# A change to a kernel

A Trainium2 kernel in Tile. Each change is traced through the code before it is run; then its result is given, and at the end why.

## The inputs

From the reference program:

~~~python
D_MODEL = 2048
BATCH = 1
SEQ = 256
DEPTH = 2
GRID_W = 64
CTX_LEN = 256
N_MIXERS = 3
EXPAND = 2
D_BRANCH = EXPAND * D_MODEL
FNET_GROUPS = 16
FNET_GROUP_DIM = D_BRANCH // FNET_GROUPS
ATTN_HEAD_DIM = 64
ATTN_Q_HEADS = D_BRANCH // ATTN_HEAD_DIM
ATTN_KV_HEADS = 8
ATTN_GROUP = ATTN_Q_HEADS // ATTN_KV_HEADS
WINDOW = 128
ATTN_BLOCK = 128
ROPE_BASE = 10000.0
GMLP_CHUNK = 128
GMLP_GROUPS = 16
GMLP_GROUP_DIM = D_BRANCH // GMLP_GROUPS
EPS = 1e-6
NEG_INF = -1e30
kernel_name = 'hybrid_fnet_swa_gmlp_prefix_dit'
_drawn_inputs = setup_inputs
def setup_inputs(seed: int = 0) -> dict:
    key = jax.random.key(seed)
    ks = jax.random.split(key, 18)
    n_of = [len(range(m, DEPTH, N_MIXERS)) for m in range(N_MIXERS)]
    kvw2 = 2 * ATTN_KV_HEADS * ATTN_HEAD_DIM
    def nrm(k, shape, s):
        return jax.random.normal(k, shape, jnp.float32) * s
    return {
        'x': nrm(ks[0], (BATCH, SEQ, D_MODEL), 1.0),
        'c': nrm(ks[1], (BATCH, D_MODEL), 1.0),
        'ctx': nrm(ks[2], (BATCH, CTX_LEN, D_MODEL), 1.0),
        'c_ctx': nrm(ks[3], (D_MODEL,), 1.0),
        'norm_g': 1.0 + nrm(ks[4], (DEPTH, D_MODEL), 0.02),
        'ada_w': nrm(ks[5], (DEPTH, D_MODEL, 3 * D_MODEL), 0.5 * D_MODEL ** -0.5),
        'ada_b': nrm(ks[6], (DEPTH, 3 * D_MODEL), 0.02),
        'w_out': nrm(ks[7], (DEPTH, D_BRANCH, D_MODEL), D_BRANCH ** -0.5),
        'fnet_w_in': nrm(ks[8], (n_of[0], D_MODEL, 2 * D_BRANCH), D_MODEL ** -0.5),
        'fnet_w_mix': nrm(ks[9], (n_of[0], FNET_GROUPS, FNET_GROUP_DIM, FNET_GROUP_DIM), FNET_GROUP_DIM ** -0.5),
        'attn_w_in': nrm(ks[10], (n_of[1], D_MODEL, 2 * D_BRANCH + kvw2), D_MODEL ** -0.5),
        'attn_sink': nrm(ks[11], (n_of[1], ATTN_Q_HEADS), 0.5),
        'gmlp_w_in': nrm(ks[12], (n_of[2], D_MODEL, 3 * D_BRANCH), D_MODEL ** -0.5),
        'gmlp_w_s': nrm(ks[13], (n_of[2], GMLP_GROUPS, GMLP_CHUNK, GMLP_CHUNK), GMLP_CHUNK ** -0.5),
        'gmlp_b_s': 1.0 + nrm(ks[14], (n_of[2], GMLP_GROUPS, GMLP_CHUNK), 0.02),
        'gmlp_ln_g': 1.0 + nrm(ks[15], (n_of[2], D_BRANCH), 0.02),
        'gmlp_ln_b': nrm(ks[16], (n_of[2], D_BRANCH), 0.02),
        'final_g': 1.0 + nrm(ks[17], (D_MODEL,), 0.02),
    }
def setup_inputs(seed=0):
    import zlib
    import numpy as np
    out = dict(_drawn_inputs(seed))
    spreads = {}
    factors = {'ctx': 4.084, 'norm_g': 8.0, 'ada_b': 4.499, 'attn_sink': 8.0, 'final_g': 2.823}
    for name, (base, spread) in spreads.items():
        noise = np.random.default_rng([zlib.crc32(name.encode()), seed]).standard_normal(out[name].shape)
        drawn = base * np.exp(spread * noise) if base else spread * noise
        out[name] = __import__('jax').numpy.asarray(drawn.astype(out[name].dtype))
    for name, factor in factors.items():
        out[name] = (out[name] * factor).astype(out[name].dtype)
    return out
~~~

## The kernel

This version passes the check below. Parts that the changes do not touch are left out, as marked.

~~~python
from contextlib import ExitStack, nullcontext
import numpy as np
import concourse.bass as bass
import concourse.tile as tile
from concourse import mybir
from concourse._compat import with_exitstack
from concourse.masks import make_identity
F32 = mybir.dt.float32
F32R = mybir.dt.float32r
AF = mybir.ActivationFunctionType
ALU = mybir.AluOpType
AX = mybir.AxisListType
P = 128
D = 2048
KT = D // P
DB = 4096
NB = DB // P
N = 256
# ... lines 19 to 23 left out
def tile_dit(ctx: ExitStack, tc: tile.TileContext, a: dict, out: bass.AP):
    nc = tc.nc
    V, S, PE, GP = nc.vector, nc.scalar, nc.tensor, nc.gpsimd
    const = ctx.enter_context(tc.tile_pool(name="const", bufs=1))
    rawp = ctx.enter_context(tc.tile_pool(name="raw", bufs=3))
    wsp = ctx.enter_context(tc.tile_pool(name="ws", bufs=6))
    actp = ctx.enter_context(tc.tile_pool(name="act", bufs=20))
    pp = ctx.enter_context(tc.tile_pool(name="ps", bufs=8, space=bass.MemoryType.PSUM))
    dram = ctx.enter_context(tc.tile_pool(name="dram", bufs=1, space=bass.MemoryType.DRAM))
    def psum():
        return pp.tile([P, 512], F32, tag="ps", name="ps")
    def raw(src, q=None):
        t = rawp.tile([P, D], F32, tag="raw", name="raw")
# ... lines 37 to 40 left out
    def act(dt=F32):
        return actp.tile([P, 512], dt, tag="act", name="act")
# ... lines 43 to 46 left out
    def split(h, l, src):
        S.copy(h, src)
        V.tensor_tensor(l, src, h.bitcast(F32), op=ALU.subtract)
# ... lines 50 to 59 left out
    def mm3(o, wh, wl, xh, xl, start, stop):
        PE.matmul(o, wh, xh, start=start, stop=False)
        PE.matmul(o, wh, xl, start=False, stop=False)
        return PE.matmul(o, wl, xh, start=False, stop=stop).ins
    epsd = const.tile([P, 1], F32, name="epsd")
    GP.memset(epsd, EPS)
    def root(r, v, t, src, bias=None, between=lambda: None):
# ... lines 67 to 71 left out
        V.tensor_tensor(t, r, r, op=ALU.mult)
        V.scalar_tensor_tensor(t, t, -0.5, v, op0=ALU.mult, op1=ALU.mult)
        return first, V.scalar_tensor_tensor(r, t, 1.5, r, op0=ALU.add, op1=ALU.mult).ins
# ... lines 75 to 140 left out
    sx = sta.enter_context(tc.tile_pool(name="sx", reuse_waits="tile", bufs=1))
    zd = [dram.tile([P, 512], F32, name=f"zd{b}") for b in range(NE)]
    wu0 = []
    with tc.tile_pool(name="st", reuse_waits="tile", bufs=1, side="right") as st, ExitStack() as sts:
# ... lines 145 to 156 left out
                t = rawp.tile([P, D], F32, tag="raw", name="raw")
# ... lines 158 to 177 left out
        for t in range(4):
            xn.append(sx.tile([P, D], F32, tag="xn", name="xn", bufs=4))
# ... lines 180 to 233 left out
        def turn_x(s, kps):
            o = {kp: psum() for kp in kps}
            for tt in range(2):
                for kp in kps:
                    for kk in range(2):
                        pe_end[0] = PE.transpose(o[kp][:, kk * N + tt * P : kk * N + (tt + 1) * P], xn[2 * s + tt][:, (2 * kp + kk) * P : (2 * kp + kk + 1) * P], ident).ins
            return o
        def copy_x(s, kp, o):
            xT[kp][s] = hxt() if kp < 4 else act()
            if kp % 2:
                S.copy(xT[kp][s], o)
# ... lines 245 to 250 left out
        def ada(*ns):
            with pinned():
                for n in ns:
# ... lines 254 to 258 left out
                    t = adat.pop(n)
                    for j in range(4):
                        pe_end[0] = PE.matmul(oa[which][j * 32 : (j + 1) * 32, :], c32[:, kg * 4 + j, :], t[:, j * 512 : (j + 1) * 512], start=kg == 0, stop=kg == 3).ins
                    if kg == 3:
                        rows.append((i, which, rows_of(which)))
        rows = []
        def rows_of(which):
            r = st.tile([P, 512], F32, tag="rows", name="rows")
            S.copy(r, oa.pop(which))
            return r
        def turn():
            i, which, r = rows.pop(0)
            o2 = psum()
            with pinned():
                for j in range(4):
                    pe_end[0] = PE.transpose(o2[:, j * P : (j + 1) * P], r[:, j * P : (j + 1) * P], ident).ins
            kq = slice(i * 4, i * 4 + 4)
            dst = gs0 if which else sh0
            mod = st.tile([P, 4, 2], F32, tag="mod", name="mod")
            V.tensor_reduce(mod, o2.rearrange("p (j r c) -> p j c r", j=4, r=4)[:, :, 0:2, :], axis=AX.X, op=ALU.add)
            V.tensor_tensor(dst[:, kq], mod, adab[:, 0, which, kq], op=ALU.add)
            if which:
                V.scalar_tensor_tensor(dst[:, kq], dst[:, kq], 1.0, ng[:, 0, kq], op0=ALU.add, op1=ALU.mult)
            else:
                V.tensor_scalar(sh16[:, kq], dst[:, kq], 16.0, None, op0=ALU.mult)
# ... lines 284 to 294 left out
        def z_split(i, t):
            h, l = ((wf if i % 2 else ws)(n, F32R) for n in ("wh", "wl"))
            split(h, l, t)
            return h, l
        def z_w(i, t, half):
            p = z_split(i, t[half])
            if half == 0:
                q = z_split(i, t[2])
                zb[i] = [tuple(x[:, b * 512 : (b + 1) * 512] for x in q) for b in range(NE - 4)]
            for j in (2 * half, 2 * half + 1):
# ... lines 305 to 311 left out
        def z_x(k):
            h, l = (ext(F32R), ext(F32R)) if k else (hxt(F32R), hxt(F32R))
            for s in range(2):
                q = slice(s * N, (s + 1) * N)
                t = xT[k // 2][s][:, (k % 2) * N : (k % 2 + 1) * N]
                V.scalar_tensor_tensor(t, t, gs0[:, k, s : s + 1], r_bc[:, q], op0=ALU.mult, op1=ALU.mult)
                S.activation(h[:, q], t, AF.Identity, bias=sh0[:, k, s : s + 1])
                z_l[k] = V.scalar_tensor_tensor(l[:, q], t, sh0[:, k, s : s + 1], h[:, q].bitcast(F32), op0=ALU.add, op1=ALU.subtract).ins
            zx[k] = (h, l)
        def z_step(k, bs=range(NE)):
            if not zo:
                zo.extend(psum() for _ in range(NE))
            with pinned():
                for b in bs:
                    pe_end[0] = mm3(zo[b], *zw[k][b], *zx[k], k == 0, k == KT - 1)
            if NE - 1 in bs:
                zx.pop(k)
        def hx_prep(k):
            i, kk = k // 2, k % 2
            h, l = h_tile(k), h_tile(k)
            for s in range(2):
                q = slice(s * N, (s + 1) * N)
                rw = rawx[i][s][:, kk * N : (kk + 1) * N]
                S.activation(h[:, q], rw, AF.Copy, scale=gs0[:, k, s : s + 1])
                V.scalar_tensor_tensor(l[:, q], rw, gs0[:, k, s : s + 1], h[:, q].bitcast(F32), op0=ALU.mult, op1=ALU.subtract)
            h, l = (x.rearrange("p (s j) -> p s j", s=2) for x in (h, l))
            with tc.issue_after(z_l[min(k + 1, k // 4 * 4 + 3)]):
                for s in range(2):
                    V.scalar_tensor_tensor(f0[:, k, s : s + 1], rawx[i][s][:, kk * N : kk * N + 1], gs0[:, k, s : s + 1], sh16[:, k, s : s + 1], op0=ALU.mult, op1=ALU.add)
                V.tensor_copy(h[:, :, 0], f0[:, k, :])
                V.tensor_tensor(l[:, :, 0], f0[:, k, :], h[:, :, 0].bitcast(F32), op=ALU.subtract)
            hx.append((h, l))
# ... lines 344 to 409 left out
        extp.append(sts.enter_context(tc.tile_pool(name="extp", reuse_waits="tile", bufs=10, side="right")))
        r3.append(sts.enter_context(tc.tile_pool(name="raw3", reuse_waits="tile", bufs=1, side="right")))
# ... lines 412 to 415 left out
        for i in range(4):
            for j in range(4):
# ... lines 418 to 436 left out
                if i == 2 and j == 2:
                    cst = wsp.tile([P, 4, P], F32, tag="ws", name="cst")
                    nc.gpsimd.dma_start(cst, a["cst"])
                    split(ch, cl, cst)
# ... lines 441 to 455 left out
    for i in range(2):
        t = act(F32R).rearrange("p (k c) -> p k c", c=64)
        split(t[:, :, 0:32], t[:, :, 32:64], wsr[:, i * 256 : (i + 1) * 256].rearrange("p (k c) -> p k c", c=32))
        sphl.append(t)
    ua = us.enter_context(tc.tile_pool(name="ua", reuse_waits="tile", bufs=2))
    def load_m(g):
# ... lines 462 to 466 left out
        V.tensor_tensor(mt[:, 0], m[:, 0], m[:, 1], op=ALU.add)
        V.tensor_tensor(mt[:, 1], m[:, 0], m[:, 1], op=ALU.subtract)
        split(mh, lr, mt)
        o = psum()
        mm3(o[:, 0:GD], ch[:, 0, :], cl[:, 0, :], mh[:, 0, :], lr[:, 0, :], True, False)
        PE.matmul(o[:, 0:GD], ch[:, 2, :], mh[:, 1, :], start=False, stop=False)
        PE.matmul(o[:, 0:GD], ch[:, 2, :], lr[:, 1, :], start=False, stop=True)
        mm3(o[:, GD : 2 * GD], ch[:, 1, :], cl[:, 1, :], mh[:, 1, :], lr[:, 1, :], True, True)
        o2 = psum()
        PE.matmul(o2[0:96, 0:GD], ch[:, 3, 0:96], mh[:, 0, :], start=True, stop=False)
        PE.matmul(o2[0:96, 0:GD], ch[:, 3, 0:96], lr[:, 0, :], start=False, stop=True)
        pqh = ua.tile([P, 512], F32R, tag="pqh", name="pqh")
        pql = ua.tile([P, 512], F32R, tag="pql", name="pql")
        split(pqh, pql, o)
        sp = ua.tile([96, GD], F32R, tag="sp", name="sp")
        S.activation(sp, o2[0:96, 0:GD], AF.Copy, scale=mk[:, g : g + 1])
        V.scalar_tensor_tensor(sp[64:96, :], o2[64:96, 0:GD], mk[64:96, g : g + 1], sp[64:96, :].bitcast(F32), op0=ALU.mult, op1=ALU.subtract)
        return pqh, pql, sp
    parts = (("m", 128, 256), ("p", 0, 130))
    fd = [dram.tile([P, 512], F32, name=f"fd{b}") for b in range(NB)]
    rawu = us.enter_context(tc.tile_pool(name="rawu", reuse_waits="tile", bufs=1))
    up = us.enter_context(tc.tile_pool(name="up", reuse_waits="tile", bufs=2))
    asp = up.tile([96, 2, 130], F32R, name="asp", bufs=1)
    for g in range(G):
        w = load_u(g) if g else wu0
        if g == 0:
            am = []
            for i in range(2):
                mh = up.tile([P, 2, P], F32R, name=f"mh{i}", bufs=1)
                ml = up.tile([P, 2, P], F32R, name=f"ml{i}", bufs=1)
                for z in (mh, ml):
                    for s in range(2):
                        S.activation(z[:, s], ident, AF.Copy, scale=0.0)
                am.append((mh, ml))
# ... lines 501 to 503 left out
        def part(xs, ks=range(KT)):
            for nm, c0, c1 in xs:
                if nm not in oa:
                    oa[nm] = psum()[0:127, 0 : 2 * (c1 - c0)].rearrange("p (s j) -> p s j", s=2)
            for k in ks:
                for nm, c0, c1 in xs:
                    wh, wl = w[k // 8][nm]
                    h, l = hx[k]
                    mm3(oa[nm], wh[:, k % 8, :], wl[:, k % 8, :], h[:, :, c0:c1], l[:, :, c0:c1], k == 0, k == KT - 1)
        if g < G - 1:
            part(parts[:1])
        else:
            mix()
            part(parts)
        if g == 0:
            o2 = psum()[0:64, 0:260].rearrange("p (s j) -> p s j", s=2)
            for k in range(KT):
                for x_ in hx[k]:
                    sp_end = PE.matmul(o2, sphl[k // 8][:, k % 8], x_[:, :, 0:130], start=k == 0 and x_ is hx[k][0], stop=k == KT - 1 and x_ is hx[k][1]).ins
            osl = up.tile([32, 2, 130], F32, name="osl", bufs=1)
            S.copy(osl, o2[32:64])
            osp = up.tile([32, 2, 130], F32, name="osp", bufs=1)
            V.tensor_tensor(osp, o2[0:32], osl, op=ALU.add)
            S.copy(asp[0:32], osp)
            S.copy(asp[64:96], osp)
            V.tensor_tensor(asp[32:64], osp, asp[0:32].bitcast(F32), op=ALU.subtract)
# ... lines 530 to 532 left out
        split(mh[0:127, :, 1:128], ml[0:127, :, 1:128], oa["m"][:, :, 1:128])
        if g < G - 1:
            if g:
                mix()
            part(parts[1:])
        ph = up.tile([127, 2, 130], F32R, tag="aph", name="aph")
        pl = up.tile([127, 2, 130], F32R, tag="apl", name="apl")
        split(ph, pl, oa["p"])
        def mix(g=g, mh=mh, ml=ml, ph=ph, pl=pl, pqh=pqh, pql=pql, sp=sp):
            for db in range(2):
# ... lines 543 to 546 left out
                mm3(gv, pqh[0:127, q2], pql[0:127, q2], mh[0:127], ml[0:127], True, True)
                gc = psum()
                gcv = gc[:, 0:260].rearrange("p (s j) -> p s j", s=2)
                PE.matmul(gcv, sp[:, q], asp, start=True, stop=False)
                mm3(gcv, pqh[0:127, q], pql[0:127, q], ph, pl, False, True)
                gsb = up.tile([P, 2, P], F32, tag="gsb", name="gsb")
                S.copy(gsb, gv)
                ft = up.tile([P, 2, N], F32, tag="ft", name="ft")
                V.tensor_tensor(ft[:, :, 0:128], gcv[:, :, 0:128], gsb, op=ALU.subtract)
                V.tensor_tensor(ft[:, :, 129:256], gcv[:, :, 1:128], gsb[:, :, 1:128], op=ALU.add)
                S.copy(ft[:, :, 128:129], gcv[:, :, 128:129])
# ... lines 558 to 561 left out
    def ada_done(i):
        layer, which, dst = ((0, 2, gt0), (1, 1, gs1), (1, 0, sh1), (1, 2, gt1))[i]
        ns = dst.shape[-1]
        V.tensor_tensor(dst, acc[:, i, 0, :, 0:ns], acc[:, i, 1, :, 0:ns], op=ALU.add)
        V.tensor_tensor(dst, dst, adab[:, layer, which, :, 0:ns], op=ALU.add)
        if (layer, which) == (1, 1):
            V.scalar_tensor_tensor(dst, dst, 1.0, ng[:, 1], op0=ALU.add, op1=ALU.mult)
    def ada_jobs():
        for pieces in ((0,), (1, 2, 3)):
            for kh in range(2):
# ... lines 572 to 576 left out
                for i in pieces:
                    for fg in range(8):
                        w = raw(a["adw"][i, kh, fg])
                        for f in range(2):
                            wf = w[:, f * 1024 : (f + 1) * 1024]
                            for s in range(2 if i < 3 else 1):
                                V.tensor_tensor_reduce(junk if s == 0 and i < 3 else wf, wf, cb[:, s], 1.0, 0.0, ALU.mult, ALU.add, acc[:, i, kh, fg * 2 + f, s : s + 1])
# ... lines 584 to 591 left out
    acc = adat.tile([P, 4, 2, KT, 2], F32, name="acc")
    with tc.tile_pool(name="yp", reuse_waits="tile", bufs=32) as ypool:
        ys = []
        for b in range(NB):
            y = ypool.tile([P, 512], F32, tag="y", name="y")
            ys.append(y)
        hs = []
        hs_end = [None] * 3
        def make_hs(k):
# ... lines 601 to 603 left out
            for s in range(2):
                q = slice(s * N, (s + 1) * N)
                t = xt[:, q]
                V.scalar_tensor_tensor(t, t, gs0[:, k, s : s + 1], r_bc[:, q], op0=ALU.mult, op1=ALU.mult)
                hs_end[1] = S.activation(h[:, q], t, AF.Identity, bias=sh0[:, k, s : s + 1]).ins
                hs_end[0] = V.scalar_tensor_tensor(l[:, q], t, sh0[:, k, s : s + 1], h[:, q].bitcast(F32), op0=ALU.add, op1=ALU.subtract).ins
            hs.append((h, l))
        with tc.tile_pool(name="zp", reuse_waits="tile", bufs=2) as zp:
            def z_out(b, o):
# ... lines 613 to 615 left out
                V.tensor_tensor(y, y, z, op=ALU.mult)
# ... lines 617 to 621 left out
            for kg in range(4):
                wr = rawp.tile([P, D], F32, tag="raw", name="raw")
                last_dma[0] = nc.sync.dma_start(wr.rearrange("p (b c) -> p b c", b=4), a["wz"][NE - 4 : NE, :, kg * 512 : (kg + 1) * 512].rearrange("b p c -> p b c")).ins
                w = []
                for i in range(2):
                    make_hs(kg * 4 + i * 2)
                    with tc.issue_after(hs_end[0]) if kg else nullcontext(), tc.issue_after(hs_end[1]) if kg else nullcontext():
                        w.append(half_split(wr, i))
                    make_hs(kg * 4 + i * 2 + 1)
                for j in range(4):
                    k = kg * 4 + j
                    for b in range(4):
                        wh, wl = w[b // 2]
                        q = slice((b % 2) * 512 + j * P, (b % 2) * 512 + (j + 1) * P)
                        mm3(o4[b], wh[:, q], wl[:, q], hs[k][0], hs[k][1], k == 0, k == KT - 1)
# ... lines 637 to 641 left out
            for b in range(NE):
# ... lines 643 to 645 left out
                V.tensor_tensor(ys[b], ys[b], z, op=ALU.mult)
            for b in range(NE + 4, NB):
# ... lines 648 to 651 left out
                for k in range(KT):
                    wh, wl = w[k // 8]
                    q = slice((k % 8) * P, (k % 8 + 1) * P)
                    mm3(o, wh[:, q], wl[:, q], hs[k][0], hs[k][1], k == 0, k == KT - 1)
# ... lines 656 to 658 left out
        def y_split0(i):
            for j in range(2):
                h, l = hxt(F32R), hxt(F32R)
                split(h, l, ys[i % 16 * 2 + j])
                yy[i, j] = (h, l)
        def evac0(k, o):
            t = xin.pop(0)
            for s in range(2):
                q = slice(s * N, (s + 1) * N)
                e = V.scalar_tensor_tensor(t[:, q], o[:, q], gt0[:, k, s : s + 1], t[:, q], op0=ALU.mult, op1=ALU.add).ins
            x1.append(t)
# ... lines 670 to 672 left out
            if k in (13, 14):
                late.append(t2)
            elif 0 < k < 15:
                V.tensor_tensor(sqs[0], sqs[0], t2, op=ALU.add)
            else:
                sqs.append(t2)
            if k == 15:
                with tc.issue_after(e):
                    for t2 in late:
                        add_end[0] = V.tensor_tensor(sqs[0], sqs[0], t2, op=ALU.add).ins
# ... lines 683 to 686 left out
        for i in range(32):
# ... lines 688 to 693 left out
            if kg >= 12:
                for k in range(sw * 8 + (kg - 12) * 2, sw * 8 + (kg - 12) * 2 + 2):
                    t = act()
                    nc.gpsimd.dma_start(t, a["xT"][:, k, :])
                    xin.append(t)
            for _ in range(ada_rate.get(i, 1)):
                next(ada)
            if i == 31:
                kv_raw = raw(a["wkv"][0])
                kv_h = wsp.tile([P, 1024], F32R, tag="ws", name="wh")
                kv_l = wsp.tile([P, 1024], F32R, tag="ws", name="wl")
                kv_w.append(S.copy(kv_h, kv_raw[:, 0:1024]).ins)
            if i == 24:
                S.activation(junk[:, 0:1], epsd, AF.Sqrt)
            edge = kg in (0, 15)
            for j, b in [(j, b) for b in range(8) for j in range(2)] if edge else [(j, b) for j in range(2) for b in range(8)]:
                q = slice(b * P, (b + 1) * P)
                mm3(o[b], w[j][0][:, q], w[j][1][:, q], *yy[i, j], kg + j == 0, kg * 2 + j == NB - 1)
                if kg == 15 and j == 1:
# ... lines 713 to 719 stand in the diff
            p_end[0] = PE.transpose(o[:, j * P : (j + 1) * P], x1[c * 4 + j][:, tb * P : (tb + 1) * P], ident).ins
        turned.append((tb, c, o))
    def x1_out(tb, c, o):
        t = act()
        S.copy(t, o)
        nc.scalar.dma_start(x1d[tb, :, c * 512 : (c + 1) * 512], t)
    p_end, turned = [None], []
    o = psum()
    p_end[0] = PE.transpose(o[0:KT, 0:P], gt1.rearrange("p k s -> p (k s)"), ident).ins
    gr = const.tile([KT, P], F32, name="gr")
    with tc.issue_after(sq_end[0]):
        S.copy(gr, o[0:KT, 0:P])
    nc.gpsimd.dma_start(gated.rearrange("o (k p) -> (o k) p", p=P), gr)
    for c in range(2):
        with tc.issue_after(p_end[0]):
            for tb in range(2):
                x1_turn(tb, c)
    with tc.issue_after(sq_end[0]):
        for _ in range(2):
            x1_out(*turned.pop(0))
    o = psum()
    for i in (1, 0):
        for t in range(4):
            with tc.issue_after(p_end[0]):
                p_end[0] = PE.matmul(o[:, t * 64 : (t + 1) * 64], sqs[i][:, t * P : (t + 1) * P], ones[:, 0:1].broadcast_to([P, 64]), start=i == 1 and t == 0, stop=i == 0 and t == 3).ins
    qr, qv, qt = (const.tile([P, 4], F32, name=f"q{n}") for n in "rvt")
    with tc.issue_after(add_end[0]):
        add_end[0] = V.tensor_tensor(kv_l, kv_raw[:, 0:1024], kv_h.bitcast(F32), op=ALU.subtract).ins
    with tc.issue_after(add_end[0]):
        rooted, q_end = root(qr, qv, qt, o.rearrange("p (t c) -> p t c", c=64)[:, 0:4, 0])
    with tc.issue_after(rooted):
        for _ in range(2):
            x1_out(*turned.pop(0))
    with tc.issue_after(p_end[0]):
        for tb in range(2):
# ... lines 755 to 757 left out
    for s in range(2):
        o = psum()[:, 0:N]
        for t in range(2):
            with tc.issue_after(p_end[0]):
                p_end[0] = PE.matmul(o[:, t * P : (t + 1) * P], qr[:, 2 * s + t : 2 * s + t + 1].broadcast_to([P, P]), ident, start=True, stop=True).ins
        spread = S.copy(r_bc1[:, s * N : (s + 1) * N], o).ins
        rows1.append(o)
    with tc.issue_after(p_end[0]):
        for tb in range(2):
# ... lines 767 to 773 left out
    V.tensor_scalar(nsink, sink, -1.0, None, op0=ALU.mult)
    def roped(dst, src, tb, pool, tag="rt", eng=V):
        t2 = pool.tile([P, 512], F32, tag=tag, name="rt")
        sv = src.rearrange("p (h d) -> p h d", d=64)
        eng.tensor_tensor(dst.rearrange("p (h d) -> p h d", d=64), sv, rope[:, 0, tb, :].unsqueeze(1).broadcast_to([P, 8, 64]), op=ALU.mult)
        s4 = src.rearrange("p (h a t i) -> p h a t i", a=2, t=2, i=16)
        t4 = t2.rearrange("p (h a t i) -> p h a t i", a=2, t=2, i=16)
        sn = rope[:, 1, tb, :].rearrange("p (a t i) -> p a t i", a=2, t=2)
        for t in range(2):
            eng.tensor_tensor(t4[:, :, :, t, :], s4[:, :, :, 1 - t, :], sn[:, :, t, :].unsqueeze(1).broadcast_to([P, 8, 2, 16]), op=ALU.mult)
        eng.tensor_tensor(dst, dst, t2, op=ALU.add)
    with tc.tile_pool(name="h1", reuse_waits="tile", bufs=16) as h1p:
        hx1 = []
        kT = []
        with tc.tile_pool(name="kvp", reuse_waits="tile", bufs=2) as kvp:
            hc1 = []
            for k in range(KT):
                hx = h1p.tile([P, 512], F32R, tag="h1", name="h1")
                hc = kvp.tile([P, 512], F32R, tag="h1c", name="h1c", bufs=16)
                t = kvp.tile([P, 512], F32, tag="ht", name="ht")
                for s, h in ((0, hx), (1, hc)):
                    q = slice(s * N, (s + 1) * N)
                    V.scalar_tensor_tensor(t[:, q], x1[k][:, q], gs1[:, k, s : s + 1], r_bc1[:, q] if k else rows1[s], op0=ALU.mult, op1=ALU.mult)
                    hx_act = S.activation(h[:, 0:N], t[:, q], AF.Identity, bias=sh1[:, k, s : s + 1]).ins
                    hx_end = V.scalar_tensor_tensor(h[:, N : 2 * N], t[:, q], sh1[:, k, s : s + 1], h[:, 0:N].bitcast(F32), op0=ALU.add, op1=ALU.subtract).ins
                if k == 0:
                    hx_first = (hx_end, hx_act)
                    with tc.issue_after(hx_act):
                        while turned:
                            x1_out(*turned.pop(0))
                hx1.append(hx)
                hc1.append(hc)
            o = [[psum() for _ in range(2)] for _ in range(4)]
            for kg in range(8):
                w = [(kv_h, kv_l)] if kg == 0 else ws_split(raw(a["wkv"][kg]))
                for j in range(2):
                    k = kg * 2 + j
                    if k == 1:
                        with tc.issue_after(hx_first[0]), tc.issue_after(hx_first[1]):
                            w.append(half_split(kv_raw, 1))
                    wh, wl = w[j]
                    for tb in range(4):
                        h = (hx1, hc1)[tb // 2][k]
                        c = (tb % 2) * P
                        for kv in range(2):
                            q = slice(kv * 512, (kv + 1) * 512)
# ... lines 820 to 832 stand in the diff
                else:
                    S.copy(t, o[tb][0])
                kr.append(t)
            for hp in range(4):
                o = psum()
                for tb in range(4):
                    PE.transpose(o[:, tb * P : (tb + 1) * P], kr[tb][:, hp * P : (hp + 1) * P], ident)
                t = act()
                S.copy(t, o)
                kT.append(t)
        y1 = []
        raw1, fin = [None], []
        oA, curw, kg1, yh = [], [None], [0], []
        with tc.tile_pool(name="at", reuse_waits="tile", bufs=2) as at:
            kk_hold = []
            kk, qq, obs, szs = {}, {}, {}, {}
# ... lines 849 to 855 left out
            def y_split(k):
# ... lines 857 to 860 left out
                split(t[:, 0:N], t[:, N : 2 * N], y1[k // 2][:, (k % 2) * N : (k % 2 + 1) * N])
                yh.append(t)
            def o1_step(k, os_, wh, wl):
                while len(yh) <= min(k + (6 if k < 12 else 2), NB - 1) and (len(yh) < 20 or fin):
                    y_split(len(yh))
                for tb in range(2):
                    mm3(os_[tb], yh[k][:, tb * P : (tb + 1) * P], yh[k][:, N + tb * P : N + (tb + 1) * P], wh, wl, k == 0, k == NB - 1)
            now, posts, rests, turns = [-1], [], [], {}
            def prep_kk(hk):
                kkh = at.tile([P, 512], F32R, tag="kkh", name="kkh")
                kkl = at.tile([P, 512], F32R, tag="kkl", name="kkl")
                b = (hk % 2) * 64
                src = kT[hk // 2][b : b + 64, :]
                with tc.issue_after(kk_hold[0]) if hk < 2 else nullcontext():
                    for c in (0, 64):
                        S.copy(kkh[c : c + 64, :], src)
                for c in (0, 64):
                    (GP if hk else V).tensor_tensor(kkl[c : c + 64, :], src, kkh[b : b + 64, :].bitcast(F32), op=ALU.subtract)
                kk[hk] = (kkh, kkl)
            def finish_q(hk, oq):
                qr = []
                for tb in range(2):
                    t = act()
                    if hk == 0:
                        roped(t, oq[tb], tb, actp, "act")
                    else:
                        t0 = act()
                        S.copy(t0, oq[tb])
                        roped(t, t0, tb, actp, "act", GP)
                    qr.append(t)
                if now[0] < 0:
                    prep_kk(hk)
                    for p2 in range(2):
                        defer.append(lambda p2=p2: q_cast(hk, p2, q_turn(p2, qr)))
                else:
                    posts.append((now[0] + 2, lambda: prep_kk(hk)))
                    for p2 in range(2):
                        turns[now[0] + 3 + p2] = lambda p2=p2: (hk, p2, q_turn(p2, qr))
            def q_turn(p2, qr):
                o = psum()
                for pr in range(2):
                    for tb in range(2):
                        c = (p2 * 2 + pr) * P
# ... lines 904 to 911 stand in the diff
                    V.tensor_tensor(qa[64:128, :], o[0:64, :], qa[0:64, :].bitcast(F32), op=ALU.subtract)
                    V.tensor_tensor(qb[0:64, :], o[64:128, :], qb[64:128, :].bitcast(F32), op=ALU.subtract)
                qq[hk, p2] = (qa, qb)
                second(low)
            def units():
                order = [("q", 0)]
                for hk in range(8):
                    if hk < 7:
                        order.append(("q", hk + 1))
                    order += [("z", b) for b in range(hk * 4, hk * 4 + 4)]
                for kind, n in order:
                    if kind == "q":
                        oq = []
                        for kg in range(4):
                            for i in range(2):
                                yield kind, n, kg * 2 + i, oq
# ... lines 928 to 935 left out
            pos = [0]
            def prep(u):
# ... lines 938 to 942 left out
                src = (kind, n, i // 2)
                if src not in raws1:
                    raws1[src] = raw(a["wq"][n, i // 2] if kind == "q" else a["wz1"][n])
                return half_split(raws1[src], i % 2)
            ready = {}
            def w_cast(n):
                if n >= len(ulist) or n in ready:
                    return
                kind, b, i, _ = ulist[n]
                if kind == "o":
                    if i:
                        ready[n] = ready[n - 1]
                        return
                    if b % 2 == 0:
                        raw1[0] = raw(a["wo1a"][b // 2])
                    t, i = raw1[0], b % 2
                    kg1[0] = b + 1
                else:
                    src = (kind, b, i // 2)
                    if src not in raws1:
                        raws1[src] = raw(a["wq"][b, i // 2] if kind == "q" else a["wz1"][b])
                    t, i = raws1[src], i % 2
                h = ws("wh", F32R)
                cast[0] = S.copy(h, t[:, i * 1024 : (i + 1) * 1024]).ins
                ready[n] = [h, None, t[:, i * 1024 : (i + 1) * 1024]]
            def w_low(n):
                if n < len(ulist) and ready[n][1] is None:
                    ready[n][1] = ws("wl", F32R)
                    V.tensor_tensor(ready[n][1], ready[n][2], ready[n][0].bitcast(F32), op=ALU.subtract)
# ... lines 972 to 977 stand in the diff
                kind, n, i, o = ulist[pos[0]]
                w = ready.pop(pos[0])[:2]
                if pos[0] == 3:
                    kk_hold.append(cast[0])
                pos[0] += 1
                if kind == "o":
                    if n == 0 and i == 0:
                        oA.extend([psum(), psum()])
                    o1_step(n * 2 + i, oA, *(t[:, i * 512 : (i + 1) * 512] for t in w))
                    return
                wh, wl = w
                if kind == "q":
                    if i == 0:
                        o += [psum(), psum()]
                    for j in range(2):
                        k = i * 2 + j
                        q = slice(j * 512, (j + 1) * 512)
                        for tb in range(2):
                            mm3(o[tb], hx1[k][:, tb * P : (tb + 1) * P], hx1[k][:, N + tb * P : N + (tb + 1) * P], wh[:, q], wl[:, q], k == 0, k == KT - 1)
                    if i == 7:
                        post(lambda: finish_q(n, o))
                else:
                    if i == 0:
# ... lines 1001 to 1035 stand in the diff
                p2, pr = (blk % 4) // 2, blk % 2
                kkh, kkl = kk[hk]
                q2 = qq[hk, p2][hh]
                mx = at.tile([P, 2], F32, tag="mx", name="mx")
                so = []
                for tb in range(2):
                    o = psum()
                    st = q2[:, (pr * 2 + tb) * P : (pr * 2 + tb + 1) * P]
                    PE.matmul(o, st, kkh, start=True, stop=False)
                    PE.matmul(o, st, kkl, start=False, stop=True)
                    V.tensor_tensor_reduce(o, o, mask[:, tb, :], -0.125, nsink[:, i : i + 1], ALU.add, ALU.min, mx[:, tb : tb + 1])
                    so.append(o)
                hds[i] = mx, so
            def s_exp(i):
                mx, so = hds[i]
                pt = at.tile([P, 2, 512], F32, tag="p", name="p")
                sm = at.tile([P, 2], F32, tag="sm", name="sm")
                es = at.tile([P, 2], F32, tag="es", name="es")
                for tb in range(2):
                    S.activation(pt[:, tb, :], so[tb], AF.Exp, bias=mx[:, tb : tb + 1], scale=-1.0, accum_out=sm[:, tb : tb + 1])
                S.activation(es, mx, AF.Exp, bias=sink[:, i : i + 1])
                hds[i] = pt, sm, es
            def s_norm(i):
                pt, sm, es = hds.pop(i)
                V.tensor_tensor(sm, sm, es, op=ALU.add)
                V.reciprocal(sm, sm)
# ... lines 1062 to 1108 stand in the diff
                emit_unit()
                if i >= 8 and defer:
                    defer.pop(0)()
            load_v(0)
# ... lines 1113 to 1127 stand in the diff
                    if i in turns:
# ... lines 1129 to 1139 stand in the diff
                    run(posts)
# ... lines 1141 to 1162 stand in the diff
                run(posts)
                now[0] += 1
                run(rests)
        with tc.tile_pool(name="fin", reuse_waits="tile", bufs=1) as fp:
            fin.append(fp)
            gbc = fp.tile([P, D], F32, name="gbc")
            nc.gpsimd.dma_start(gbc, gated.broadcast_to([P, D]))
            x2 = []
            for tb in range(2):
                x2.append([act() for _ in range(4)])
                for c in range(4):
                    nc.gpsimd.dma_start(x2[tb][c], x1d[tb, :, c * 512 : (c + 1) * 512])
            fg = fp.tile([P, D], F32, name="fg")
            nc.gpsimd.dma_start(fg, a["fg"].broadcast_to([P, D]))
            ss = fp.tile([P, 10], F32, name="ss")
            def evac(tb, cb, o):
                q, t, x = slice(cb * 512, (cb + 1) * 512), act(), x2[tb][cb]
                V.tensor_tensor(t, o, gbc[:, q], op=ALU.mult)
                V.tensor_tensor(x, x, t, op=ALU.add)
                S.activation(t, x, AF.Square, accum_out=ss[:, tb * 4 + cb : tb * 4 + cb + 1])
                if cb < 3:
                    GP.tensor_tensor(x, x, fg[:, q], op=ALU.mult)
            def part(tb, j, o):
                q, t, x = slice(1536 + j * 256, 1792 + j * 256), act()[:, 0:256], x2[tb][3][:, j * 256 : (j + 1) * 256]
                V.tensor_tensor(t, o, gbc[:, q], op=ALU.mult)
                V.tensor_tensor(x, x, t, op=ALU.add)
                S.activation(t, x, AF.Square, accum_out=ss[:, 8 + j : 9 + j])
            def known(tb, w, src, b):
                t = fp.tile([P, 1], F32, tag=f"kn{w}{tb}", name="kn")
                if w > 1:
                    V.tensor_reduce(t, src, axis=AX.X, op=ALU.add)
                    src = t
                u = fp.tile([P, 1], F32, tag=f"ku{w}{tb}", name="ku")
                V.tensor_scalar(u, src, 1.0 / D, b, op0=ALU.mult, op1=ALU.add)
# ... lines 1197 to 1204 left out
            for kg in range(16):
                w = ws_split(raw(a["wo1b"][kg]))
                for j in range(2):
                    k = kg * 2 + j
                    wh, wl = w[j]
                    for tb in range(2):
                        for c in range(2):
                            q = slice(c * 512, (c + 1) * 512)
                            mm3(o[tb][c], yh[k][:, tb * P : (tb + 1) * P], yh[k][:, N + tb * P : N + (tb + 1) * P], wh[:, q], wl[:, q], k == 0, k == NB - 1)
# ... lines 1214 to 1217 left out
            def step(k, tb, wh, wl, q=slice(0, 512)):
                mm3(o[tb][:, q], yh[k][:, tb * P : (tb + 1) * P], yh[k][:, N + tb * P : N + (tb + 1) * P], wh[:, q], wl[:, q], k == 0, k == (NB - 1, NB - 5)[tb])
            def finish(tb, col, base):
                r, v, t = (fp.tile([P, 1], F32, name=f"f{n}{tb}") for n in "rvt")
                root(r, v, t, ss[:, col : col + 1], base)
                for c in (2, 0, 3, 1):
                    t = x2[tb][c]
                    if c == 3:
                        V.scalar_tensor_tensor(t, t, r, fg[:, c * 512 : (c + 1) * 512], op0=ALU.mult, op1=ALU.mult)
                    elif c == 2:
                        V.tensor_scalar(t, t, r, None, op0=ALU.mult)
                    else:
                        S.activation(t, t, AF.Copy, scale=r)
                    (nc.scalar if tb and c == 1 else nc.sync).dma_start(out[tb * P : (tb + 1) * P, c * 512 : (c + 1) * 512], t)
            held = []
            for kg in range(8):
# ... lines 1234 to 1236 left out
                else:
                    w = []
                    for i in range(2):
                        if kg * 2 + i < 13:
                            for j in range(2):
                                h, l = act(F32R), act(F32R)
                                split(h, l, t[:, (i * 2 + j) * 512 : (i * 2 + j + 1) * 512])
                                w.append((h, l))
# ... lines 1245 to 1247 left out
                for j in range(4):
# ... lines 1249 to 1251 left out
                    else:
                        held.append((kg * 4 + j, w[j]))
# ... lines 1254 to 1260 left out
            V.tensor_tensor(t, o[1], gbc[:, 1536:2048], op=ALU.mult)
            V.tensor_tensor(x, x, t, op=ALU.add)
            for j in range(2):
                oh = psum()[:, 0:256]
                for i, (k, (wh, wl)) in enumerate(held[-4:]):
                    q = slice(j * 256, (j + 1) * 256)
                    mm3(oh, yh[k][:, P : 2 * P], yh[k][:, N + P : 2 * N], wh[:, q], wl[:, q], i == 0, i == 3)
                part(1, j, oh)
# ... lines 1269 to 1274 left out
def _tables():
# ... lines 1276 to 1293 left out
    pos = np.stack([np.floor(tok / 64), tok % 64], 1)
    an = (pos[:, :, None] * inv[None, None, :]).astype(f64)
# ... lines 1296 to 1305 left out
def _layout(i):
# ... lines 1307 to 1312 left out
    m["xT"] = ac(xp.T.reshape(KT, P, 512).transpose(1, 0, 2))
    feat = lambda v: v.reshape(v.shape[:-1] + (-1, P))
    m["cc"] = ac(np.stack([i["c"][0].reshape(KT, P), i["c_ctx"].reshape(KT, P)], -1).transpose(1, 0, 2))
    b = i["ada_b"].reshape(2, 3, KT, P).transpose(3, 0, 1, 2)
    m["adab"] = ac(np.stack([b, b], -1))
    g = i["norm_g"].reshape(2, KT, P).transpose(2, 0, 1)
# ... lines 1319 to 1325 left out
    sp = np.concatenate([wf[:, :DB].reshape(KT, P, G, GD)[..., 0], wf[:, :DB].reshape(KT, P, G, GD)[..., 128]], -1)
    m["wsp"] = ac(sp.transpose(1, 0, 2).reshape(P, KT * 32))
# ... lines 1328 to 1332 left out
    m["wz"] = ac(wf[:, DB + 512 :].reshape(KT, P, NB - 4, P).transpose(2, 1, 0, 3).reshape(NB - 4, P, D))
# ... lines 1334 to 1341 left out
    m["wz1"] = ac(wa[:, DB + 1024 :].reshape(KT, P, NB, P).transpose(2, 1, 0, 3).reshape(NB, P, D))
# ... lines 1343 to 1361 left out
~~~

## The check

Each version is built for the chip and then run in the instruction-level simulator with its race detector on. The run must end, and the outputs must be finite and agree with the reference within bounds. A version can fail by a data race, a semaphore race, a deadlock, NaN or inf, wrong values, a read of memory that it has not written, or a refusal by the build. The simulator fills memory that was never written with NaN and refuses most reads of bytes that still belong to an earlier tile. Tile gives a tile its slot at its first write; tiles of one tag take their slots in the order in which the code first writes them, while other ready work may be reordered; a deadlock over slots is found when the kernel is built.

## Change 1, to the kernel above

~~~diff
--- before.py
+++ after.py
@@ -713,7 +713,7 @@
                     evac0(sw * 8 + b, o[b])
     x1d = dram.tile([2, P, D], F32, name="x1d")
     gated = dram.tile([1, D], F32, name="gated")
-    vd = dram.tile([8, 32, 16, P], F32, name="vd")
+    vd = dram.tile([8, 32, 16, 64], F32, name="vd")
     def x1_turn(tb, c):
         o = psum()
         for j in range(4):
@@ -820,13 +820,10 @@
                             mm3(o[tb][kv], h[:, c : c + P], h[:, N + c : N + c + P], wh[:, q], wl[:, q], k == 0, k == KT - 1)
             kr = []
             for tb in range(4):
-                for half in range(2):
-                    t = kvp.tile([P, 4, 2, 64], F32R, tag="v", name="v", bufs=3)
-                    src = o[tb][1][:, half * 256 : (half + 1) * 256].rearrange("p (h d) -> p h d", d=64)
-                    split(t[:, :, 0, :], t[:, :, 1, :], src)
-                    for g in range(4):
-                        dst = vd[half * 4 : half * 4 + 4, :, tb * 4 + g, :].rearrange("h j c -> j h c")
-                        nc.gpsimd.dma_start(dst, t[g * 32 : g * 32 + 32].rearrange("p h s d -> p h (s d)").bitcast(F32))
+                t = kvp.tile([P, 512], F32, tag="v", name="v", bufs=4)
+                S.copy(t, o[tb][1])
+                for g in range(4):
+                    nc.gpsimd.dma_start(vd[:, :, tb * 4 + g, :].rearrange("h j d -> j h d"), t[g * 32 : g * 32 + 32].rearrange("p (h d) -> p h d", d=64))
                 t = kvp.tile([P, 512], F32, tag="kr", name="kr", bufs=4)
                 if tb < 2:
                     roped(t, o[tb][0], tb, kvp)
@@ -904,8 +901,8 @@
                         PE.transpose(o[:, (pr * 2 + tb) * P : (pr * 2 + tb + 1) * P], qr[tb][:, c : c + P], ident)
                 return o
             def q_cast(hk, p2, o):
-                qa = at.tile([P, 512], F32R, tag="qa", name="qa", bufs=3)
-                qb = at.tile([P, 512], F32R, tag="qb", name="qb", bufs=3)
+                qa = at.tile([P, 512], F32R, tag="qa", name="qa", bufs=4)
+                qb = at.tile([P, 512], F32R, tag="qb", name="qb", bufs=4)
                 S.copy(qa[0:64, :], o[0:64, :])
                 S.copy(qb[64:128, :], o[64:128, :])
                 def low():
@@ -972,6 +969,16 @@
             def w_prep(n):
                 w_cast(n)
                 w_low(n)
+            def second(f):
+                if now[0] < 0:
+                    f()
+                else:
+                    rests.append((now[0], f))
+            def post(f):
+                if now[0] < 0:
+                    f()
+                else:
+                    posts.append((now[0] + 1, f))
             def emit_unit():
                 if pos[0] >= len(ulist):
                     return
@@ -1001,35 +1008,24 @@
                         o.append(psum())
                     for k in range(i * 8, i * 8 + 8):
                         q = slice((k % 8) * P, (k % 8 + 1) * P)
-                        mm3(o[0][:, 0:N], wh[:, q], wl[:, q], hx1[k][:, 0:N], hx1[k][:, N : 2 * N], k == 0, k == KT - 1)
+                        for part in (0, 1) if k < KT - 1 else (1, 0):
+                            if part == 0:
+                                PE.matmul(o[0], wh[:, q], hx1[k], start=k == 0, stop=k == KT - 1)
+                            else:
+                                PE.matmul(o[0][:, 0:N], wl[:, q], hx1[k][:, 0:N], start=False, stop=False)
                     if i == 1:
-                        post(lambda: finish_z(n, o[0][:, 0:N]))
-            def post(f):
-                if now[0] < 0:
-                    f()
-                else:
-                    posts.append((now[0] + 1, f))
+                        post(lambda: finish_z(n, o[0]))
             def finish_z(n, o):
-                if n % 2 == 0:
-                    szs[n // 2] = at.tile([P, 2, N], F32, tag="th", name="th")
-                th = szs[n // 2][:, n % 2, :]
-                S.activation(th, o, AF.Tanh, scale=0.5)
-                def rest():
-                    V.scalar_tensor_tensor(th, th, 1.0, o, op0=ALU.add, op1=ALU.mult)
-                    zdone.add(n)
-                    emit_y(n // 2)
-                second(rest)
-            def second(f):
-                if now[0] < 0:
-                    f()
-                else:
-                    rests.append((now[0], f))
-            zdone = set()
-            def emit_y(quad):
-                if not {2 * quad, 2 * quad + 1} <= zdone or quad not in obs:
-                    return
-                y1.append(act())
-                V.scalar_tensor_tensor(y1[quad], obs.pop(quad).rearrange("p b n -> p (b n)"), 0.5, szs.pop(quad).rearrange("p b n -> p (b n)"), op0=ALU.mult, op1=ALU.mult)
+                if n % 4 == 0:
+                    szs[n // 4] = at.tile([P, 4, N], F32, tag="th", name="th", bufs=1)
+                th = szs[n // 4][:, n % 4, :]
+                zs = at.tile([P, N], F32, tag="zs", name="zs", bufs=1)
+                S.copy(zs, o[:, N : 2 * N])
+                def total():
+                    V.tensor_tensor(zs, o[:, 0:N], zs, op=ALU.add)
+                    S.activation(th, zs, AF.Tanh, scale=0.5)
+                    rests.append((now[0] + 1, lambda: V.scalar_tensor_tensor(th, th, 1.0, zs, op0=ALU.add, op1=ALU.mult)))
+                second(total)
             pts, hds = {}, {}
             def s_max(i):
                 hk, blk, hh = i // 8, i // 2, i % 2
@@ -1062,47 +1058,30 @@
                 for tb in range(2):
                     S.activation(pt[:, tb, :], pt[:, tb, :], AF.Copy, scale=sm[:, tb : tb + 1])
                 pts[i] = pt
-            ph, pl = (at.tile([P, 16, 4, 2, 32], F32R, tag=n, name=n, bufs=1) for n in ("ph", "pl"))
+            pall = at.tile([P, 2, 16, 4, 2, 32], F32, tag="pall", name="pall", bufs=1)
             vrep = [None]
             def load_v(hk):
-                vrep[0] = at.tile([P, 16, P], F32R, tag="vr", name="vr", bufs=1)
+                vrep[0] = at.tile([P, 16, 64], F32, tag="vr", name="vr", bufs=1)
                 for b in range(4):
-                    nc.gpsimd.dma_start(vrep[0][b * 32 : b * 32 + 32].bitcast(F32), vd[hk])
-            def head(i):
-                c = i % 2 * 2 + i // 2 % 2
-                return ph[:, :, c], pl[:, :, c]
+                    nc.gpsimd.dma_start(vrep[0][b * 32 : b * 32 + 32], vd[hk])
             def x_turn(i):
-                t = at.tile([P, 2, 512], F32, tag="pt", name="pt", bufs=1)
-                V.transpose(t.rearrange("p t n -> p (t n)"), pts.pop(i).rearrange("p t n -> p (t n)"))
-                pts[i] = t.rearrange("p t (b i) -> p b t i", i=32)
-            def x_high(i):
-                S.copy(head(i)[0], pts[i])
-            def x_low(i):
-                h, l = head(i)
-                V.tensor_tensor(l, pts.pop(i), h.bitcast(F32), op=ALU.subtract)
-            def stage_o(quad):
+                V.transpose(pall[:, i % 2, :, i // 2 % 4].rearrange("p b t i -> p t b i"), pts.pop(i).rearrange("p t (b j) -> p t b j", j=32))
+            def stage_o():
                 oo = [psum() for _ in range(4)]
                 for b in range(16):
-                    for x in (pl, ph):
+                    for hh in range(2):
                         for g in range(4):
                             q = slice(g * 32, g * 32 + 32)
-                            PE.matmul(oo[g][:, 0:N], vrep[0][q, b, :], x[q, b].rearrange("p c t i -> p (c t i)"), start=b == 0 and x is pl, stop=b == 15 and x is ph)
+                            PE.matmul(oo[g][hh * 64 : hh * 64 + 64, 0:N], vrep[0][q, b, :], pall[q, hh, b].rearrange("p k t i -> p (k t i)"), start=b == 0, stop=b == 15)
                 return oo
-            def evac_o(quad, oo):
-                ob = obs[quad] = at.tile([P, 2, N], F32, tag="ob", name="ob", bufs=1)
-                def part(g, hh, c):
-                    dst = ob[hh * 64 : hh * 64 + 64].rearrange("p b (t g i) -> p b t g i", t=2, g=4)[:, :, :, g, :]
-                    return dst, oo[g][c : c + 64, hh * P : hh * P + P].rearrange("p (b t i) -> p b t i", b=2, t=2)
-                for g in range(4):
-                    for hh in range(2):
-                        S.copy(*part(g, hh, 64))
-                def rest():
+            def emit_y(hk, oo):
+                th = szs.pop(hk)
+                for p2 in range(2):
+                    y1.append(act())
                     for g in range(4):
-                        for hh in range(2):
-                            dst, src = part(g, hh, 0)
-                            V.tensor_tensor(dst, src, dst, op=ALU.add)
-                    emit_y(quad)
-                second(rest)
+                        dst, z = (x.rearrange("p k (t g i) -> p k t g i", t=2, g=4)[:, :, :, g, :] for x in (y1[-1].rearrange("p (k n) -> p k n", k=2), th[:, p2 * 2 : p2 * 2 + 2]))
+                        src = oo[g][:, p2 * P : (p2 + 1) * P].rearrange("p (k t i) -> p k t i", k=2, t=2)
+                        V.scalar_tensor_tensor(dst, src, 0.5, z, op0=ALU.mult, op1=ALU.mult)
             for i in range(10):
                 w_prep(pos[0])
                 w_prep(pos[0] + 1)
@@ -1113,15 +1092,16 @@
             w_prep(pos[0])
             w_prep(pos[0] + 1)
             engines = {mybir.EngineType.PE, mybir.EngineType.DVE, mybir.EngineType.Activation}
-            share = (1, 2, 2, 3)
             def run(jobs):
                 for p in [p for p in jobs if p[0] <= now[0]]:
                     jobs.remove(p)
                     p[1]()
+            share = (1, 1, 2, 2, 2, 3, 2, 3)
             with tc.manual_schedule(engines=engines):
                 w_cast(pos[0] + 2)
                 for i in range(65):
-                    now[0], m, on = i, share[i % 4] if i < 64 else 4, i < 64
+                    on = i < 64
+                    now[0], m = i, share[i % 8] if on else 4
                     turned = None
                     if on:
                         s_max(i)
@@ -1129,11 +1109,9 @@
                         turned = turns.pop(i)()
                     if on:
                         s_exp(i)
-                    if i:
-                        x_low(i - 1)
+                    w_prep(pos[0] + 2)
                     if on:
                         s_norm(i)
-                    w_prep(pos[0] + 2)
                     run(rests)
                     for k in range(1, m):
                         w_cast(pos[0] + 2 + k)
@@ -1141,22 +1119,18 @@
                     if turned:
                         q_cast(*turned)
                     emit_unit()
-                    oo = stage_o(i // 4 - 1) if i % 4 == 0 and i else None
+                    oo = stage_o() if i % 8 == 0 and i else None
+                    if m > 1:
+                        w_low(pos[0] + 2)
                     if on:
                         x_turn(i)
-                    if m > 1:
-                        w_low(pos[0] + 2)
                     run(rests)
-                    if m == 1:
-                        w_cast(pos[0] + 2)
-                    if on:
-                        x_high(i)
                     for _ in range(m - 1):
                         w_low(pos[0] + 2)
                         emit_unit()
                     if oo:
-                        posts.insert(0, (i + 1, lambda q=i // 4 - 1, oo=oo: evac_o(q, oo)))
-                        if i % 8 == 0 and on:
+                        emit_y(i // 8 - 1, oo)
+                        if on:
                             load_v(i // 8)
                     w_cast(pos[0] + 2)
                 now[0] += 1
~~~

### Trace

1. The hunks, in order.
 - `vd` shrinks from `[8, 32, 16, P]` to `[8, 32, 16, 64]`, in DRAM.
 - The V store now uses one F32 `[P, 512]` tile `v` (bufs=4) per `tb`, filled by `S.copy`, then four DMAs.
 - `qa`/`qb` go from bufs=3 to 4.
 - `second` and `post` move above `emit_unit`.
 - The z unit becomes one 512-wide product over `hx1[k]` plus one `wl` product.
 - `finish_z` uses `th` `[P, 4, N]` with bufs=1 and a new tag `zs` with bufs=1; `zdone` and the old `emit_y` go.
 - `ph`/`pl` become F32 `pall`; `vr` becomes F32 and 64 wide. `x_high`, `x_low` and `evac_o` go, and `emit_y(hk, oo)` reads PSUM directly.
 - `share` becomes eight entries, and `stage_o` runs every eighth step.

2. V store and load. Tile `t` is written by `S.copy(t, o[tb][1])`. Each DMA reads 32 partitions as `p (h d)`, 8 by 64, and writes `vd[:, :, tb * 4 + g, :]` viewed as `j h d`: [32, 8, 64] on both sides. `tb` 0..3 and `g` 0..3 cover indices 0..15. `load_v` reads `vd[hk]`, [32, 16, 64], into each of four partition groups. All bytes are written before the read.

3. z product. At k=0, part 0 writes all 512 columns with `start=True`, so the `wl` product adds onto columns 0:N. At k=15 the order `(1, 0)` puts the `stop` last. Columns 0:N hold wh·h + wl·h and columns N:2N hold wh·l. `V.tensor_tensor(zs, o[:, 0:N], zs, ...)` has one PSUM input, which the Trainium skill on PSUM allows. The sum is right.

4. Transpose and `stage_o`. The input `p t b j` is [P, 2, 16, 32], and the output view has the same extents with b stepping 256 elements, t stepping 32 and i stepping 1. Thus `pall[q, hh, b]` holds key j on the partition and (k, t, i) in 256 columns. Is a bank shared by row tiles? `oo[g]` gives each row group g its own bank, and `hh` selects partitions 0..63 or 64..127, which are separate quadrants, so the second `start` leaves the first group's bits alone. Both operands are F32. The Trainium skill does not say whether the vector transpose takes this three-dimensional output.

5. Unit positions. The order is q0, then per head hk: q(hk+1) and four z. A q yields 8 units. The yields of z are left out, but `k in range(i * 8, i * 8 + 8)` with `if i == 1` shows 2 units. So q0 takes 0..7, q1 8..15, z0..z3 16..23, q2 24..31. The prologue `for i in range(10)` emits 10, so step 0 starts at position 10. Shares 1,1,2,2,2,3,2,3 sum to 16.
 - Steps 0..3 emit 10; 11; 12,13; 14,15.
 - Step 4 emits 16,17 (z0 ends); step 5 emits 18..20 (z1 ends); step 6 emits 21,22 (z2 ends); step 7 emits 23..25 (z3 ends).
 One z finishes per step here.

6. Is single-slot `zs` enough in that regime? z0 ends in step 4, so `finish_z(0)` runs at `run(posts)` of step 5. It copies `zs` and queues `total` at 5, which runs at the second `run(rests)` of step 5 and queues the last operation for 6. Step 6 runs it at the first `run(rests)`, before `run(posts)` copies the next `zs`. In this regime the slot is free in traced order.

7. Middle trip, step 8: does `emit_y(0)` see finished values? z3 ends in step 7; step 8 posts copy `zs`; the second `run(rests)` of step 8 adds and takes Tanh, then appends `(now[0] + 1, ...)`, due at 9. At the end of step 8 `emit_y(i // 8 - 1, oo)` runs. It reads `th[:, 2:4]` while slot 3 holds only tanh(z/2); the `(th + 1) * zs` product is traced in step 9. The dependency tracking preserves that traced order, so blocks n % 4 == 3 get wrong, finite gates. This is one fault, visible only if the kernel builds.

8. Last trip, where the q units end. Head 6 starts at position 104: q7 is 104..111 and z24..z27 are 112..119. Head 7 has no q (`if hk < 7`), so z28 is 120,121. Period 6 starts at 10 + 96 = 106: steps 48..54 emit 106; 107; 108,109; 110,111; 112,113; 114..116; 117,118. Step 55 emits 119, 120, 121. Both z27 (119) and z28 (121) end there, and both posts are due at 56.

9. Step 56 `run(posts)` therefore runs `finish_z(27)` and then `finish_z(28)`, before any `total`. In the Activation order inside `tc.manual_schedule(engines=engines)` stand copy of zs(27), copy of zs(28), then Tanh of zs(27). With `bufs=1`, the copy of zs(28) is that tile's first write and needs zs(27) released. Its remaining accessors are the vector add, the Tanh behind it on the same queue, and the product of step 57. Copy 28 waits for Tanh 27, and Tanh 27 stands behind copy 28: a cycle, if the manual schedule fixes traced order on these engines as its engine set indicates.

10. Does `th` give a second cycle? `finish_z(28)` has n % 4 == 0 and takes a new `th`, also bufs=1. Its first write is Tanh 28 in step 56. The old `th` is still read by `emit_y(6)` at the end of step 56 and touched by the z27 product in step 57. That product is traced after `s_norm(57)`, whose `es` comes from `s_exp(57)`, behind Tanh 28 on Activation. So even with a second `zs` slot the queues would wait on each other.

11. Remaining places. `q_cast` at steps 7 and 8 serves `s_max(8)` and `s_max(12)`; four slots suffice. `second` is defined before its first call. `emit_y` has one PSUM input and shapes [P, 2, 2, 32] on all operands. `load_v` follows `stage_o` in order.

12. Weighing. Two slot cycles at step 56 arise from the schedule of units against single-slot tags, and such deadlocks are found at build. The early read in step 8 would give wrong values but is met only in a run. The forecast is a deadlock at build, with wrong values as the fallback should the builder reorder Activation work.

Verdict before the run: it deadlocks (chance of passing: 5 in 100).

### Result

The version deadlocked.

~~~text
DeadlockException: Deadlock detected!
Tile raw_15300 (needed by I-15301, InstDMACopy from kernel.py::38) is waiting for a slot of tag 'raw' (without tag= or offset=, a tile's tag is its name) of pool 'raw' (bufs=3); all of that tag's slots are held by raw_14849, raw_15102, raw_15169.
Tile zs_14883 (needed by I-14884, InstTensorCopy from kernel.py::1023) is waiting for a slot of tag 'zs' (without tag= or offset=, a tile's tag is its name) of pool 'at' (bufs=1); all of that tag's slots are held by zs_14880.
Tile ps_15067 (needed by I-15068, InstMatmult from kernel.py::1040) is waiting for a slot of tag 'ps' (without tag= or offset=, a tile's tag is its name) of pool 'ps' (bufs=8); all of that tag's slots are held by ps_14814, ps_14862, ps_14889, ps_14906, ps_14907, ps_14908, ps_14909, ps_15063.
If the tiles on a line above must be live at the same time, raise bufs= for their tag or give some of them another tag.
  line 1332, in kernel: with tile.TileContext(nc, schedule_with_timeline_sim=True) as tc:
~~~

## Trying a fix

Step 9 found it: `zs_14883` (z28) waits for `zs_14880` (z27) in the one-slot tag `zs`; the `raw` and `ps` lines queue behind. The repair must also cover step 10's early `th` write and step 7's late product, both ahead of `emit_y`.

~~~diff
--- before.py
+++ after.py
@@ -1018,12 +1018,12 @@
             def finish_z(n, o):
                 if n % 4 == 0:
-                    szs[n // 4] = at.tile([P, 4, N], F32, tag="th", name="th", bufs=1)
+                    szs[n // 4] = at.tile([P, 4, N], F32, tag="th", name="th", bufs=2)
                 th = szs[n // 4][:, n % 4, :]
                 zs = at.tile([P, N], F32, tag="zs", name="zs", bufs=1)
-                S.copy(zs, o[:, N : 2 * N])
                 def total():
+                    S.copy(zs, o[:, N : 2 * N])
                     V.tensor_tensor(zs, o[:, 0:N], zs, op=ALU.add)
                     S.activation(th, zs, AF.Tanh, scale=0.5)
-                    rests.append((now[0] + 1, lambda: V.scalar_tensor_tensor(th, th, 1.0, zs, op0=ALU.add, op1=ALU.mult)))
+                    V.scalar_tensor_tensor(th, th, 1.0, zs, op0=ALU.add, op1=ALU.mult)
                 second(total)
             pts, hds = {}, {}
~~~

Each `total` now finishes its use of `zs` before the next copy, and before `emit_y`; the second `th` slot holds z28 while head 6 is read. It adds 4 KiB per partition, still below the `at` pool before the change. At step 56 PSUM peaks at eight: z27, z28, z29, one q turn and four from `stage_o`. Unprinted users of the pools and the transpose's strided output remain the risk, but passing is likelier. Chance of passing: 77 in 100.

The patched version passed the check.

The pass confirms that the slots of `zs` and `th` free in order and that `emit_y` reads finished gates; it was not run on a chip. The three changes were not tested apart. "both ahead of `emit_y`" misplaces step 7's product: it came after `emit_y`. The patch cures the fault. It gives up letting the product wait a step after its Tanh, the early `zs` copy, and `th`'s single slot.

## Why change 1 failed

The rule, stated with the check, is that a tile gets its slot at its first write. With hand-fixed queues and no free slot, no use of the old tile may therefore stand behind that write on its queue, or depend on work that does. Before the change `tag="th"` took the pool's two slots, Tanh read PSUM with no `zs` between, and `zdone` held `emit_y` back until both products were traced. Step 7's fault has its own rule: Tile preserves the traced order of a read and a later write, so a product traced after its reader comes too late.

On a chip. The build stops while the instructions are being ordered, so no program exists and nothing reaches a chip.

The trace in hindsight. Step 9 decided it: copy 28 before Tanh 27, one slot. Its condition on `manual_schedule` keeping traced order was a guess; the message agrees with it.

Step 7's second fault holds in the code, though no run showed it: z3's product is due at step 9, after `emit_y(0)` in step 8. Step 7 is false for one block of those it names: z31 ends in step 59, so its product is due at step 61, before `emit_y(7)` in step 64, and its gate would be right. In the patched version each product stands in its `total`, so z3's is traced in step 8 before `emit_y(0)`.

Step 10's `th` cycle holds by the code too. There the second slot answers it: Tanh 28 no longer waits for `emit_y(6)`. Step 5 rested on left-out lines for two units per z; the outcome fits. The pass settles, for the simulator only, step 4's doubt about the transpose output.

To carry over. When a hand-ordered loop reuses a tag's slots, run the unit schedule to its end, also where a kind of unit drops out. Check whether a first write that reuses a slot stands ahead, on its queue, of a use of the earlier tile or of work on which such a use depends.
